# A change to a kernel

A Trainium2 kernel in raw Bass. Each change is traced through the code before it is run; then its result is given, and at the end why.

## The inputs

From the reference program:

~~~python
D_MODEL = 2048
BATCH = 1
SEQ = 256
DEPTH = 2
CHUNK = 64
GDN_HEADS = 8
GDN_HEAD_DIM = 128
GDN_WIDTH = GDN_HEADS * GDN_HEAD_DIM
GDN_CONV = 4
CONV_WIDTH = 1024
CONV_KERNEL = 31
ATT_HEADS = 8
ATT_KV_HEADS = 2
ATT_HEAD_DIM = 128
ATT_WIDTH = ATT_HEADS * ATT_HEAD_DIM
ATT_KV_WIDTH = ATT_KV_HEADS * ATT_HEAD_DIM
IDX_HEADS = 8
IDX_HEAD_DIM = 64
TOPK_MAX = 256
QBLOCK = 128
REL_BUCKETS = 32
REL_MAX_DIST = 128
N_BRANCH = 3
EPS = 1e-6
IN_SPLITS = (3 * GDN_WIDTH, GDN_WIDTH, GDN_HEADS, GDN_HEADS, 2 * CONV_WIDTH, CONV_WIDTH,
             ATT_WIDTH, ATT_KV_WIDTH, ATT_KV_WIDTH, ATT_WIDTH, IDX_HEADS * IDX_HEAD_DIM,
             IDX_HEAD_DIM, IDX_HEADS, N_BRANCH * D_MODEL)
N_IN = sum(IN_SPLITS)
kernel_name = 'hybrid_gdn_conformer_dsa_trunk'
_drawn_inputs = setup_inputs
def setup_inputs(seed: int = 0) -> dict:
    key = jax.random.key(seed)
    ks = jax.random.split(key, 24)
    d = D_MODEL
    def nrm(k, shape, scale):
        return jax.random.normal(k, shape, jnp.float32) * scale
    return {
        'x': nrm(ks[0], (BATCH, SEQ, d), 1.0),
        'c': nrm(ks[1], (BATCH, d), 1.0),
        'rel_bias': nrm(ks[2], (REL_BUCKETS, ATT_HEADS), 0.5),
        'w_ada': nrm(ks[3], (DEPTH, d, 3 * d), 0.5 * d ** -0.5),
        'b_ada': nrm(ks[4], (DEPTH, 3 * d), 0.02),
        'norm_g': 1.0 + nrm(ks[5], (DEPTH, d), 0.02),
        'w_in': nrm(ks[6], (DEPTH, d, N_IN), d ** -0.5),
        'b_gate': nrm(ks[7], (DEPTH, N_BRANCH * d), 0.02),
        'conv_a_w': nrm(ks[8], (DEPTH, GDN_CONV, 3 * GDN_WIDTH), GDN_CONV ** -0.5),
        'a_log': jnp.log(jax.random.uniform(ks[9], (DEPTH, GDN_HEADS), jnp.float32, 1.0, 16.0)),
        'dt_bias': -4.0 + nrm(ks[10], (DEPTH, GDN_HEADS), 0.5),
        'gdn_norm_g': 1.0 + nrm(ks[11], (DEPTH, GDN_HEAD_DIM), 0.02),
        'w_proj_a': nrm(ks[12], (DEPTH, GDN_WIDTH, d), GDN_WIDTH ** -0.5),
        'conv_b_w': nrm(ks[13], (DEPTH, CONV_KERNEL, CONV_WIDTH), CONV_KERNEL ** -0.5),
        'conv_b_b': nrm(ks[14], (DEPTH, CONV_WIDTH), 0.02),
        'ln_b_g': 1.0 + nrm(ks[15], (DEPTH, CONV_WIDTH), 0.02),
        'ln_b_b': nrm(ks[16], (DEPTH, CONV_WIDTH), 0.02),
        'w_proj_b': nrm(ks[17], (DEPTH, CONV_WIDTH, d), CONV_WIDTH ** -0.5),
        'q_norm_g': 1.0 + nrm(ks[18], (DEPTH, ATT_HEAD_DIM), 0.02),
        'k_norm_g': 1.0 + nrm(ks[19], (DEPTH, ATT_HEAD_DIM), 0.02),
        'w_proj_c': nrm(ks[20], (DEPTH, ATT_WIDTH, d), ATT_WIDTH ** -0.5),
        'w_out': nrm(ks[21], (DEPTH, d, d), d ** -0.5),
    }
def setup_inputs(seed=0):
    import zlib
    import numpy as np
    out = dict(_drawn_inputs(seed))
    spreads = {}
    factors = {'rel_bias': 4.21,
     'b_ada': 3.475,
     'norm_g': 7.317,
     'b_gate': 8.0,
     'gdn_norm_g': 8.0,
     'conv_b_b': 8.0,
     'ln_b_g': 8.0,
     'ln_b_b': 8.0,
     'q_norm_g': 8.0,
     'k_norm_g': 8.0}
    for name, (base, spread) in spreads.items():
        noise = np.random.default_rng([zlib.crc32(name.encode()), seed]).standard_normal(out[name].shape)
        drawn = base * np.exp(spread * noise) if base else spread * noise
        out[name] = jnp.asarray(drawn.astype(out[name].dtype))
    for name, factor in factors.items():
        out[name] = (out[name] * factor).astype(out[name].dtype)
    return out
~~~

## The kernel

This version passes the check below. Parts that the changes do not touch are left out, as marked.

~~~python
from contextlib import ExitStack
import math
import numpy as np
import concourse.bass as bass
from concourse import mybir
F32 = mybir.dt.float32
F32R = mybir.dt.float32r
ALU = mybir.AluOpType
ACT = mybir.ActivationFunctionType
AX = mybir.AxisListType
P = 128
D = 2048
T = 256
DEPTH = 2
KT = D // P
HEADS = 8
# ... lines 17 to 20 left out
TAPS_B = 31
CW = 1024
CT = CW // P
# ... lines 24 to 26 left out
BUCKETS = 32
# ... lines 28 to 30 left out
COL = {}
# ... lines 32 to 35 left out
    COL[_n] = _at
    _at += _s
N_IN = _at
MISC = IDIM + 3 * HEADS
MH = IDIM
HK = 2
GW = 512
HC = P * HK * GW
RING = 4
G_IN = KT // HK
G_PR = CT // HK
GROUPS = 2 + 1 + 1 + 4 + 6 + 2 + 2 + 2 + 12 + 12 + 4
HCL = 36 * G_IN + 12 * G_PR
# ... lines 49 to 67 left out
    def put(name, v, at=0):
# ... lines 69 to 94 left out
def trunk(nc, xt, cvec, rel_bias, w_ada, w_in, w_pa, w_pb, w_pc, w_out, params, consts, hot, out):
    ctx = ExitStack()
    with ctx:
        base = 16512
        def sb(name, kb, shape, dt=F32, off=0):
            return nc.alloc_sbuf_tensor_at(name, [P] + list(shape), dt, offset=base + int(kb * 1024) + off)
        raw = sb("raw", 0, [RING, HK, GW])
        wh = sb("wh", 16, [RING, HK, GW], F32R)
        wl = sb("wl", 32, [RING, HK, GW], F32R)
        ah = sb("ah", 48, [KT, T], F32R)
# ... lines 105 to 114 left out
        cond = tiny("cond", [KT])
        craw = tiny("craw", [KT])
        mods = tiny("mods", [2 * KT])
        gout = tiny("gout", [KT])
        gsc = tiny("gsc", [KT])
        hbg = tiny("hbg", [3 * KT])
# ... lines 121 to 134 left out
        rbt = tiny("rbt", [HEADS])
# ... lines 136 to 138 left out
        merged = sb("merged", 98, [KT, T])
# ... lines 140 to 145 left out
        pad = TAPS_B - 1
        upad = sb("upad", 170, [CT, pad + T])
# ... lines 148 to 164 left out
        glt = sb("glt", 162, [4, T])
# ... lines 166 to 184 left out
        state = sb("state", 187, [HEADS, P])
        vnew = [sb("vnew0", 191, [HEADS, P]), sb("vnew1", 94, [HEADS, P])]
        osq = sb("osq", 138, [CT, T])
        ors = sb("ors", 154, [CT, T])
# ... lines 189 to 195 stand in the diff
        hotsb = sb("hotsb", 114, [2 * T])
        rbb = sb("rbb", 116, [P])
        stage = sb("stage", 118, [2, 2 * T])
        ps = nc.alloc_psum_tensor("ps", [P, 8, 512], F32)
        pb = [ps[:, 4 + n, :] for n in range(4)]
        skew = nc.dram_tensor("skew", (HEADS, P, 2 * T), F32, kind="Internal").ap()
        x1 = nc.dram_tensor("x1", (P, KT * T), F32, kind="Internal").ap()
        sems = {}
        def sem(name):
            if name not in sems:
                sems[name] = ctx.enter_context(nc.semaphore(name))
            return sems[name]
        def c_(name, at=0, n=None):
            o, s = CON[name]
            return con[:, o + at:o + at + (n or s)]
        ident, ones = c_("ident"), c_("ones")
        def p_(layer, name, at=0, n=None):
            o, s = PAR[name]
            return par[:, layer, o + at:o + at + (n or s)]
        def spread(ap, at, shape):
            return ap.unsqueeze(at).broadcast_to(shape)
        raw_landed = [sem(f"raw_landed{n}") for n in range(RING)]
        gemm_free = [sem("gemm_free0"), sem("gemm_free1")]
# ... lines 219 to 224 stand in the diff
        GATE = {"a": 0, "b": 1, "c": 2}
        SHIFT, SCALE, GATING = 0, 1, 2
        TURN = G_IN + G_PR
        UNIT_A, UNIT_W = 4, 3
        SCALE_SIDE = UNIT_A + 3 * UNIT_W - 1
        def mod_units(layer):
            first = layer * 3 * KT
            return first, first + KT, first + 2 * KT
        def turn_units(layer, br, last):
            if br == "b":
                part = (layer, GATING, UNIT_A) if not last else (layer + 1, SHIFT, 0)
            elif br == "a":
                part = (layer + 1, SHIFT, UNIT_A) if not last else (layer + 1, SCALE, 0)
# ... lines 238 to 249 left out
        def _(sp):
            sp.dma_start(craw[:], cvec).then_inc(sem("c_landed"), 16)
            sp.dma_start(con[:], consts).then_inc(sem("con_landed"), 16)
            sp.dma_start(hotsb[0:BUCKETS, :], hot).then_inc(sem("hot_landed"), 16)
# ... lines 254 to 266 stand in the diff
                    sp.wait_ge(sem("x_done"), 4 * layer + j + 1)
                    sp.dma_start(dst.rearrange("p (k t) -> p k t", t=T)[:, 4 * j:4 * j + 4], xs[:, 4 * j:4 * j + 4]
                                 ).then_inc(sem(f"stored{j}"), 16)
                for j in range(4):
                    sp.wait_ge(sem(f"stored{j}"), 16 * (layer + 1))
            for layer in range(DEPTH):
                h0 = layer * HCL
                def stream(src, col, k0, hc, slot):
                    sp.wait_ge(sem("raw_free"), hc + 1)
                    sp.sem_inc(sem("load_issued"), 1)
                    sp.dma_start(raw[:, slot], src[layer, :, k0:k0 + HK, bass.ds(col, GW)]
                                 ).then_inc(raw_landed[slot], 16)
                def group(src, col, hc, n=G_IN, unit=None):
                    for j in range(n):
                        stream(src, col, j * HK, hc + j, j % RING)
                        if unit and j % 4 == 1:
                            unit(j // 4)
                def mod_load(l, part, kt, u, s):
                    sp.wait_ge(sem("mod_used"), u + 1)
                    sp.sem_inc(sem("load_issued"), 1)
# ... lines 287 to 305 stand in the diff
                            sp.dma_start(mraw[:, :, IDIM + HEADS:MISC],
                                         wi[layer, :, :, COL["beta"]:COL["beta"] + 2 * HEADS]
                                         ).then_inc(sem("misc_landed"), 16)
                    if name == "qc":
                        if layer > 0:
                            sp.wait_ge(sem("w_used"), h0 - 4 * G_IN + RING)
                        else:
                            for n in range(2):
                                sp.wait_ge(sem(f"skew{n}"), 16 * HEADS // 2)
# ... lines 315 to 326 left out
                for br in "cba":
                    if br == "b":
# ... lines 329 to 331 left out
                        def unit(n):
                            if n == 0:
                                sp.wait_ge(sem("o_sq"), layer + 1)
# ... lines 335 to 338 left out
                    def turn(i, last):
                        plan = turn_units(layer, br, last) if br != "c" else None
                        unit = unit2 = None
                        if plan:
                            l, part, kt = plan
                            at = passes[(part + 1) % 3] + kt
# ... lines 345 to 361 left out
                sp.wait_ge(sem("y_split"), 3 * (layer + 1))
                src = xt if layer == 0 else x1
                sp.dma_start(xs[:], src.rearrange("p (k t) -> p k t", t=T)).then_inc(sem("x_landed"), 16)
                for i in range(4):
                    unit = None
                    if layer < DEPTH - 1:
                        def unit(n):
                            for m in ((0, 1), (2,))[n]:
                                kt = UNIT_A + UNIT_W * i + m
                                mod_load(layer + 1, SCALE, kt, passes[2] + kt, kt % 2)
                    group(wo, i * GW, i * G_IN + hc, unit=unit)
                hc += 4 * G_IN
                assert hc == h0 + HCL
                if layer == DEPTH - 1:
                    store(layer)
        @block.gpsimd
        def _(pool):
            for n in range(RING):
                pool.sem_inc(sem("raw_free"), 1)
            for h in range(HEADS):
                pool.wait_ge(sem("bias_row"), h + 1)
                pool.dma_start(skew[h], stage[:, h % 2, :]).then_inc(sem(f"skew{h % 2}"), 16)
            with pool.Fori(0, DEPTH * HCL // RING) as i:
                for s in range(RING):
                    pool.wait_ge(sem("w_rounded"), i * RING + (s + 1))
                    nc.gpsimd.tensor_tensor(wl[:, s], raw[:, s], wh[:, s].bitcast(F32), ALU.subtract
                                            ).then_inc(sem("w_split"), 1)
                    pool.wait_ge(sem("w_split"), i * RING + (s + 1))
                    pool.sem_inc(sem("raw_free"), 1)
        @block.scalar
        def _(act):
            A = nc.scalar
            def tanh_half(o, i, b=0.0):
                return A.activation(o, i, ACT.Tanh, bias=b, scale=0.5)
            def pairv(pair):
                return ps[:, 2 * pair:2 * pair + 2, :].rearrange("p b (c t) -> p (b c) t", t=T)
            def rounds(hc, n, s0=0):
                for j in range(n):
                    s = (s0 + j) % RING
                    uses = hc + (j - s)
                    act.wait_ge(raw_landed[s], uses * (16 // RING) + 16)
                    act.wait_ge(sem("w_used"), hc + (j + 1))
                    A.copy(wh[:, s], raw[:, s]).then_inc(sem("w_rounded"), 1)
            def root_mean(layer):
                act.wait_ge(sem("ss_ready"), layer + 1)
                A.activation(rst[:], pb[1][:, 0:T], ACT.Sqrt, bias=epsb[:, 0:1], scale=1.0 / D
                             ).then_inc(sem("rms_ready"), 1)
            act.wait_ge(sem("c_landed"), 16)
            tanh_half(cond[:], craw[:]).then_inc(sem("cond_tanh"), 1)
            act.wait_ge(sem("x_landed"), 16)
            act.wait_ge(sem("eps_ready"), 1)
            for q in range(4):
                A.activation(merged[:, 4 * q:4 * q + 4], xs[:, 4 * q:4 * q + 4], ACT.Square
                             ).then_inc(sem("sq_ready"), 1)
# ... lines 416 to 452 stand in the diff
                    act.wait_ge(sem("w_used"), hc)
                    if n == 1:
                        act.wait_ge(sem("misc_landed"), 32 * L1)
                        A.copy(mh[:], mraw[:]).then_inc(sem("mh_ready"), 1)
                    if n == 0:
                        act.wait_ge(sem("hT_ready"), 4 * L1)
                    if n < 2:
                        A.activation(sqk[:, 4 * n:4 * n + 4], pairv(n), ACT.Square)
                        A.activation(dst, pairv(n), ACT.Copy, scale=p_(layer, "q_g")).then_inc(gemm_free[n], 1)
                    elif n == 2:
# ... lines 463 to 465 left out
                        A.copy(vt[:], ps[:, 1, :].rearrange("p (c t) -> p c t", t=T)).then_inc(gemm_free[0], 1)
                    else:
                        A.copy(dst, pairv(1)).then_inc(gemm_free[1], 1)
                act.wait_ge(sem("misc_done"), L1)
                A.copy(mrow[0:MISC, :], pb[0][0:MISC, 0:T]).then_inc(sem("mrow_ready"), 1)
                A.copy(ki[0:64, :], pb[0][0:64, 0:T]).then_inc(sem("ki_ready"), 1)
# ... lines 472 to 478 left out
                tanh_half(gt2[:], tok[:, :, HEADS:2 * HEADS]).then_inc(sem("beta_tanh"), 1)
# ... lines 480 to 484 left out
                def attend_relu(qb):
                    keys = P * (qb + 1)
                    act.wait_ge(sem("idx_done"), 2 * layer + qb + 1)
                    for bnk in range(4):
                        h = (bnk % 2) * 4 + bnk // 2
                        last = A.activation(rl[:, h:h + 3:2, 0:keys],
                                            pb[bnk].rearrange("p (c t) -> p c t", t=T)[:, :, 0:keys], ACT.Relu)
                    last.then_inc(sem("relu_ready"), 1)
                def attend_exp(qb):
                    keys = P * (qb + 1)
                    act.wait_ge(sem("max_ready"), 2 * layer + qb + 1)
                    for h in range(HEADS):
                        last = A.activation(probs[:, h, 0:keys], probs[:, h, 0:keys], ACT.Exp, bias=mx[:, h:h + 1],
                                            accum_out=ssum[:, h:h + 1])
                    last.then_inc(sem("exp_ready"), 1)
# ... lines 500 to 503 left out
                def attend_pt(qb):
                    act.wait_ge(sem("pt_done"), 2 * layer + qb + 1)
                    for kt in range(qb + 1):
                        last = A.copy(pt[:, kt, :, :],
                                      ps[:, 4 + 2 * kt:6 + 2 * kt, :].rearrange("p b (c t) -> p (b c) t", t=P))
                    last.then_inc(sem("pt_ready"), 1)
# ... lines 510 to 518 left out
                def norm_rs(n):
# ... lines 520 to 523 left out
                    A.activation(nsq[n % 2][:], nsq[n % 2][:], ACT.Exp, scale=-0.5).then_inc(sem("nrs_ready"), 1)
                steps = [attend_relu, attend_exp, attend_pt, attend_out]
                for n in range(8):
# ... lines 527 to 546 left out
                    if 1 <= n <= 6:
                        act.wait_ge(sem("conv_a"), 6 * layer + n)
                        tanh_half(ctan[:], cacc[:]).then_inc(sem("conv_a_tanh"), 1)
                    if n >= 6:
                        act.wait_ge(sem("w_used"), hc)
# ... lines 552 to 556 left out
                    act.wait_ge(sem("w_used"), i * TURN + (at + G_IN))
# ... lines 558 to 595 left out
                    act.wait_ge(sem("w_used"), used)
# ... lines 597 to 618 left out
                A.activation(ors[:], ps[:, 4:8, :].rearrange("p b (c t) -> p (b c) t", t=T), ACT.Sqrt,
                             bias=epsb[:, 0:1], scale=1.0 / P).then_inc(sem("o_rms"), 1)
                rounds(hc + 1, 3, 1)
                act.wait_ge(sem("ln_out"), L1)
                tanh_half(lnt[:], ub[:]).then_inc(sem("yb_tanh"), 1)
# ... lines 624 to 627 left out
                act.wait_ge(sem("w_used"), proj_end)
                A.copy(yh[:], ub[:]).then_inc(sem("yh_ready"), 1)
# ... lines 630 to 638 left out
                act.wait_ge(sem("w_used"), hc)
                A.copy(yh[:], qg).then_inc(sem("yh_ready"), 1)
# ... lines 641 to 646 left out
                for q in range(3):
                    act.wait_ge(sem("merge_done"), 12 * layer + 9 + q)
                    A.copy(ah[:, 4 * q:4 * q + 4], merged[:, 4 * q:4 * q + 4]).then_inc(sem("mgh_ready"), 1)
                rounds(hc + 3 * TURN + G_IN, G_PR)
                act.wait_ge(sem("merge_done"), 12 * L1)
                A.copy(ah[:, 12:16], merged[:, 12:16]).then_inc(sem("mgh_ready"), 1)
# ... lines 653 to 661 left out
                if layer < DEPTH - 1:
                    act.wait_ge(sem("x_done"), 4 * L1)
                    A.activation(merged[:, 12:16], xs[:, 12:16], ACT.Square).then_inc(sem("sq_ready"), 1)
                assert hc == L1 * HCL
        @block.tensor
        def _(pe):
            M = nc.tensor
            def three(o, ls, rs, last, start):
                (lh, ll), (rh, rr) = ls, rs
                M.matmul(o, lh, rh, start=start, stop=False, skip_group_check=True)
                M.matmul(o, lh, rr, start=False, stop=False, skip_group_check=True)
                return M.matmul(o, ll, rh, start=False, stop=last, skip_group_check=True)
            def gemm(hc, gn, pair, act_, n=G_IN, kv=False, before=None, quarter=None):
                pe.wait_ge(gemm_free[pair], gn + 1)
                for j in range(n):
                    if quarter and j % 2 == 0:
                        pe.wait_ge(sem(quarter[0]), quarter[1] + j // 2 + 1)
                    pe.wait_ge(sem("w_split"), hc + (j + 1))
                    s = j % RING
                    for k in range(HK):
# ... lines 682 to 685 left out
                        for ct in range(4):
                            o = ps[:, 2 * pair + ct // 2, (ct % 2) * T:(ct % 2 + 1) * T]
                            last = kt == n * HK - 1
                            start = kt == 0 and ct % 2 == 0
                            if kv and ct >= 2:
                                tt = ct - 2
                                mm = three(o, (mv[0][:, tt * P:(tt + 1) * P], mv[1][:, tt * P:(tt + 1) * P]),
                                           (wh[:, s, k, T:2 * T], wl[:, s, k, T:2 * T]), last, start)
                            else:
# ... lines 695 to 700 stand in the diff
                pe.sem_inc(gemm_free[n], 1)
            pe.wait_ge(sem("con_landed"), 16)
            def sum_squares(layer, q):
                pe.wait_ge(sem("sq_ready"), 4 * layer + q + 1)
                for kt in range(4 * q, 4 * q + 4):
                    mm = M.matmul(pb[1][:, 0:T], ones, merged[:, kt], start=kt == 0, stop=kt == KT - 1)
                if q == 3:
# ... lines 708 to 720 stand in the diff
                                  ones[:, 0:1], start=True, stop=True)
                mm.then_inc(sem("mod_summed"), 1)
            H = (ah, al)
            Y = (yh, yl)
# ... lines 725 to 744 stand in the diff
                group(1, H)
                pe.wait_ge(sem("misc_split"), L1)
                pe.wait_ge(sem("mods_ready"), L1)
                pe.wait_ge(sem("ub_ready"), L1)
                for kt in range(KT):
                    mm = three(pb[0][0:MISC, 0:T], (mh[:, kt], ml[:, kt]), (ah[:, kt], al[:, kt]),
                               kt == KT - 1, kt == 0)
                mm.then_inc(sem("misc_done"), 1)
                def turn_misc():
                    pe.wait_ge(sem("mrow_ready"), L1)
                    for tt in range(TT):
                        mm = M.transpose(pb[1][:, tt * MISC:(tt + 1) * MISC], mrow[0:MISC, tt * P:(tt + 1) * P],
                                         c_("ident", 0, MISC)[0:MISC, :])
                    mm.then_inc(sem("misc_turned"), 1)
# ... lines 759 to 767 left out
                def index_scores(qb):
# ... lines 769 to 776 left out
                    for h in range(IH):
                        r = slice(64 * (h % 2), 64 * (h % 2) + 64)
                        o = pb[2 * (h % 2) + h // 4][:, (h // 2 % 2) * T:(h // 2 % 2) * T + keys]
                        mm = M.matmul(o, qi[r, h // 2, qb * P:(qb + 1) * P], ki[r, 0:keys], start=True, stop=True)
                    mm.then_inc(sem("idx_done"), 1)
                def logits(qb):
# ... lines 783 to 790 left out
                    for h in range(HEADS):
                        o = pb[h // 2][:, (h % 2) * T:(h % 2) * T + keys]
                        mm = M.matmul(o, qk[:, h, qb * P:(qb + 1) * P], qk[:, 8 + h // 4, 0:keys], start=True,
                                      stop=True)
                    mm.then_inc(sem("logits_done"), 1)
                def turn_probs(qb):
# ... lines 797 to 799 left out
                    for kt in range(qb + 1):
                        for h in range(HEADS):
                            mm = M.transpose(ps[:, 4 + 2 * kt + h // 4, (h % 4) * P:(h % 4 + 1) * P],
                                             probs[:, h, kt * P:(kt + 1) * P], ident)
                    mm.then_inc(sem("pt_done"), 1)
                def values(qb):
                    pe.wait_ge(sem("pt_ready"), 2 * layer + qb + 1)
                    for kv in range(KVH):
                        for kt in range(qb + 1):
                            mm = M.matmul(ps[:, 4 + kv, :], vt[:, kt, kv * P:(kv + 1) * P],
                                          pt[:, kt, 4 * kv:4 * kv + 4, :].rearrange("p h t -> p (h t)"),
                                          start=kt == 0, stop=kt == qb)
                    mm.then_inc(sem("pv_done"), 1)
                steps = [index_scores, logits, turn_probs, values]
                def norm_sums(n):
# ... lines 815 to 817 left out
                    for b in range(2):
                        mm = M.matmul(pb[2 + b], ones, nsq[n % 2][:, 2 * b:2 * b + 2].rearrange("p c t -> p (c t)"),
                                      start=True, stop=True)
                    mm.then_inc(sem("norm_ss"), 1)
# ... lines 822 to 889 left out
                def ln_sum():
# ... lines 891 to 893 left out
                    mm.then_inc(sem("ln_sum"), 1)
                def ln_var():
# ... lines 896 to 898 left out
                    mm.then_inc(sem("ln_var"), 1)
                def scan_w(c):
# ... lines 901 to 905 left out
                    mm.then_inc(sem("scan_w"), 1)
                def scan_o(c):
# ... lines 908 to 913 left out
                    for h in range(HEADS):
# ... lines 915 to 917 left out
                        mm = M.matmul(o, vnew[c % 2][:, h], aT[:, h, tt, r], start=c == 0, stop=True)
                    mm.then_inc(sem("scan_o"), 1)
                    if c < NCH - 1:
                        for h in range(HEADS):
                            mm = M.matmul(ps[:, 4 + h // 4, (h % 4) * P:(h % 4 + 1) * P],
                                          kdec[:, h, tt * P:(tt + 1) * P], vnew[c % 2][:, h], start=True, stop=True)
                        mm.then_inc(sem("scan_k"), 1)
                def o_sums():
                    pe.wait_ge(sem("o_sq"), L1)
                    for b in range(4):
                        mm = M.matmul(pb[b], ones, osq[:, 2 * b:2 * b + 2].rearrange("p c t -> p (c t)"),
                                      start=True, stop=True)
                    mm.then_inc(sem("o_ss"), 1)
# ... lines 931 to 942 left out
                gn = [gn[0] + 4, gn[1] + 4]
# ... lines 944 to 951 left out
                gn = [gn[0] + 4, gn[1] + 4]
# ... lines 953 to 972 left out
        def _(dve):
# ... lines 974 to 976 left out
            def pairv(pair):
                return ps[:, 2 * pair:2 * pair + 2, :].rearrange("p b (c t) -> p (b c) t", t=T)
            V.memset(epsb[:, 0:1], EPS)
# ... lines 980 to 987 stand in the diff
                dve.sem_inc(sem(name), 1)
            dve.wait_ge(sem("cond_tanh"), 1)
            V.scalar_tensor_tensor(cond[:], cond[:], 1.0, craw[:], ALU.add, ALU.mult)
            V.drain()
            V.tensor_scalar(cond[:], cond[:], 0.5, None, ALU.mult)
            def normed_x():
                dve.wait_ge(sem("rms_ready"), 1)
                V.reciprocal(rst[:], rst[:])
                V.drain()
# ... lines 997 to 1015 stand in the diff
                side = acc[:, which].rearrange("p (b n) -> p b n", b=4)
                wide = ps[:, 4:8, :]
                V.scalar_tensor_tensor(wide if UNIT_A <= kt < last else side,
                                       modw[s][:].rearrange("p (b n) -> p b n", b=4), cond[:, kt:kt + 1],
                                       wide if UNIT_A < kt <= last else side, ALU.mult, ALU.add
                                       ).then_inc(sem("mod_used"), 1)
            def mods_from(layer, part):
# ... lines 1023 to 1051 stand in the diff
                        V.drain()
                    for kt in range(4 * q, 4 * q + 4):
# ... lines 1054 to 1067 stand in the diff
                        for ct in range(4 * half, 4 * half + 4):
                            o = ps[:, 4 + ct // 2, (ct % 2) * T:(ct % 2 + 1) * T]
                            back = pad - n
                            w = p_(layer, "conv_b", ct * TAPS_B + back, 1)
                            if n == 0:
                                V.tensor_scalar(o, upad[:, ct, back:back + T], w, None, ALU.mult)
                            else:
                                V.scalar_tensor_tensor(o, upad[:, ct, back:back + T], w, o, ALU.mult, ALU.add)
                        V.drain()
                def conv_b_out(half):
                    for ct in range(4 * half, 4 * half + 4):
# ... lines 1079 to 1084 stand in the diff
                conv_b_out(0)
                conv_b(1, 0, CONV_MISC)
                dve.wait_ge(sem("mh_ready"), L1)
                V.tensor_tensor(ml[:], mraw[:], mh[:].bitcast(F32), ALU.subtract).then_inc(sem("misc_split"), 1)
# ... lines 1089 to 1164 left out
                def conv_a(i):
                    dve.wait_ge(sem("w_used"), hc + (i + 1) * G_IN)
# ... lines 1167 to 1177 left out
                    last.then_inc(gemm_free[i % 2], 1)
# ... lines 1179 to 1217 left out
                    dve.wait_ge(sem("w_used"), i * TURN + (at + TURN))
# ... lines 1219 to 1321 left out
                def scan_s(c):
                    dve.wait_ge(sem("scan_k"), 3 * layer + c + 1)
                    for h in range(HEADS):
                        dk = ps[:, 4 + h // 4, (h % 4) * P:(h % 4 + 1) * P]
                        if c == 0:
                            last = V.tensor_copy(state[:, h], dk)
                        else:
                            last = V.scalar_tensor_tensor(state[:, h], state[:, h], elast[:, h, c:c + 1], dk,
                                                          ALU.mult, ALU.add)
                    last.then_inc(sem("scan_s"), 1)
# ... lines 1332 to 1384 left out
                def turn_mods(i, br, last):
                    plan = turn_units(layer, br, last)
                    if plan:
                        l, part, kt = plan
                        at = passes[(part + 1) % 3] + kt
# ... lines 1390 to 1392 left out
                        for n in range(4):
                            mod_unit(k0 + (kt + n), k0 + (at + n), n % 2, 0 if part == GATING else 1 - part)
                for i in range(3):
                    turn_mods(i, "b", False)
                    merge(i, hc, 12 * layer + 4, False)
                turn_mods(3, "b", True)
                merge(3, hc, 12 * layer + 4, False)
# ... lines 1400 to 1406 stand in the diff
                last_layer = layer == DEPTH - 1
                for i in range(3):
                    turn_mods(i, "a", False)
                    merge(i, hc, 12 * layer + 8, False)
                turn_mods(3, "a", True)
                def merged_low(q):
                    dve.wait_ge(sem("mgh_ready"), 4 * layer + q + 1)
                    V.tensor_tensor(al[:, 4 * q:4 * q + 4], merged[:, 4 * q:4 * q + 4],
                                    ah[:, 4 * q:4 * q + 4].bitcast(F32), ALU.subtract
                                    ).then_inc(sem("merged_split"), 1)
                for q in range(3):
                    merged_low(q)
                merge(3, hc, 12 * layer + 8, False)
# ... lines 1420 to 1426 stand in the diff
                    if not last_layer:
                        for kt in range(UNIT_A + UNIT_W * j, UNIT_A + UNIT_W * (j + 1)):
                            mod_unit(kt, passes[2] + kt, kt % 2, 0, SCALE_SIDE)
                    hc += G_IN
                    dve.wait_ge(sem("w_used"), hc)
                    for ct in range(4):
                        n = 4 * j + ct
                        o = ps[:, 2 * (j % 2) + ct // 2, (ct % 2) * T:(ct % 2 + 1) * T]
                        last = V.scalar_tensor_tensor(xs[:, n], o, gout[:, n:n + 1], xs[:, n], ALU.mult, ALU.add)
                    last.then_inc(gemm_free[j % 2], 1)
# ... lines 1437 to 1453 left out
              "b_gate": by_channel(b_gate, 3 * KT), "conv_a": taps(conv_a_w, 24), "conv_b": taps(conv_b_w, CT),
# ... lines 1455 to 1472 left out
~~~

## The check

Each version is built for the chip and then run in the instruction-level simulator with its race detector on. The run must end, and the outputs must be finite and agree with the reference within bounds. A version can fail by a data race, a semaphore race, a deadlock, NaN or inf, wrong values, a read of memory that it has not written, or a refusal by the build. The simulator fills memory that was never written with NaN and refuses most reads of bytes that still belong to an earlier tile.

## Change 1, to the kernel above

~~~diff
--- before.py
+++ after.py
@@ -189,7 +189,7 @@
         lst = sb("lst", 170, [2, T])
         lnt = sb("lnt", 122, [CT, T])
         xs = sb("xs", 130, [KT, T])
-        adaw = [sb(f"adaw{n}", at, [D]) for n, at in enumerate((154, 162, 187, 195))]
+        adaw = [sb(f"adaw{n}", at, [4, GW]) for n, at in enumerate((154, 162, 187, 195))]
         modw = [sb("modw0", 146, [D]), sb("modw1", 162, [D])]
         acc = sb("acc", 170, [2, D])
         rst = sb("rst", 146, [T])
@@ -219,6 +219,7 @@
         ada_landed = [sem(f"ada_landed{n}") for n in range(4)]
         mod_landed = [sem(f"mod_landed{n}") for n in range(2)]
         wi = w_in.rearrange("l (k p) n -> l p k n", p=P)
+        wa = w_ada.rearrange("l (k p) n -> l p k n", p=P)
         wo = w_out.rearrange("l (k p) n -> l p k n", p=P)
         wp = {"a": w_pa.rearrange("l (k p) n -> l p k n", p=P), "b": w_pb.rearrange("l (k p) n -> l p k n", p=P),
               "c": w_pc.rearrange("l (k p) n -> l p k n", p=P)}
@@ -254,13 +255,14 @@
             sp.dma_start(rbt[0:BUCKETS, :], rel_bias).then_inc(sem("rb_landed"), 16)
             sp.dma_start(xs[:], xt.rearrange("p (k t) -> p k t", t=T)).then_inc(sem("x_landed"), 16)
             sp.dma_start(par[:], params).then_inc(sem("par_landed"), 16)
-            for part in (SHIFT, SCALE):
-                with sp.Fori(0, KT // 4) as j:
-                    for s in range(4):
-                        sp.wait_ge(sem("ada_used"), j * 4 + (part * KT + s + 1))
-                        sp.sem_inc(sem("load_issued"), 1)
-                        sp.dma_start(adaw[s][:], w_ada[0, bass.ds((j * 4 + s) * P, P), part * D:(part + 1) * D]
-                                     ).then_inc(ada_landed[s], 16)
+            def ada_quarter(q):
+                for part in (SHIFT, SCALE):
+                    for j in range(4):
+                        n = 8 * q + 4 * part + j
+                        if n >= 4:
+                            sp.wait_ge(sem("ada_used"), n - 3)
+                        sp.dma_start(adaw[j][:], wa[0, :, 4 * j:4 * j + 4, part * D + q * GW:part * D + (q + 1) * GW]
+                                     ).then_inc(ada_landed[j], 16)
             def store(layer):
                 dst = out if layer == DEPTH - 1 else x1
                 for j in range(4):
@@ -287,19 +289,30 @@
                     sp.dma_start(modw[s][:], w_ada[l, bass.ds(kt * P, P), part * D:(part + 1) * D]
                                  ).then_inc(mod_landed[s], 16)
                 hc = h0
-                for i in range(2):
-                    group(wi, i * GW + COL["glu"], hc)
-                    if i == 0 and layer > 0:
-                        store(layer - 1)
-                    group(wi, i * GW + (COL["glu"] + CW), hc + G_IN)
-                    hc += 2 * G_IN
+                first, second = COL["glu"], COL["glu"] + CW
+                if layer == 0:
+                    for q in range(4):
+                        ada_quarter(q)
+                        for col in (first, second, first + GW):
+                            for j in range(2 * q, 2 * q + 2):
+                                stream(wi, col, j * HK, hc, hc % RING)
+                                hc += 1
+                    group(wi, second + GW, hc)
+                    hc += G_IN
+                else:
+                    for i in range(2):
+                        group(wi, first + i * GW, hc)
+                        if i == 0:
+                            store(layer - 1)
+                        group(wi, second + i * GW, hc + G_IN)
+                        hc += 2 * G_IN
                 for name, n in (("qc", 2), ("kc", 1), ("qi", 1)):
                     for g in range(n):
                         group(wi, COL[name] + g * GW, hc)
                         hc += G_IN
                         if name == "qc" and g == 0:
                             if layer == 0:
-                                sp.wait_ge(sem("ada_used"), 4 + 2 * KT)
+                                sp.wait_ge(sem("ada_used"), 32)
                             sp.dma_start(mraw[:, :, 0:IDIM + HEADS],
                                          wi[layer, :, :, COL["ki"]:COL["ki"] + IDIM + HEADS]
                                          ).then_inc(sem("misc_landed"), 16)
@@ -416,37 +429,59 @@
             root_mean(0)
             act.wait_ge(sem("rb_landed"), 16)
             act.wait_ge(sem("con_landed"), 16)
-            for h in range(HEADS):
-                if h:
-                    act.wait_ge(sem("bias_mm"), h)
-                A.activation(rbb[0:BUCKETS, :], ones[0:BUCKETS, :], ACT.Copy, scale=rbt[0:BUCKETS, h:h + 1]
-                             ).then_inc(sem("rbb_ready"), 1)
-                act.wait_ge(sem("bias_mm"), h + 1)
-                if h >= 2:
-                    act.wait_ge(sem(f"skew{h % 2}"), 16 * (h // 2))
-                A.copy(stage[:, h % 2, :], pb[2 + h % 2]).then_inc(sem("bias_row"), 1)
+            def bias_rows(h0):
+                for h in range(h0, h0 + 2):
+                    if h:
+                        act.wait_ge(sem("bias_mm"), h)
+                    A.activation(rbb[0:BUCKETS, :], ones[0:BUCKETS, :], ACT.Copy, scale=rbt[0:BUCKETS, h:h + 1]
+                                 ).then_inc(sem("rbb_ready"), 1)
+                    act.wait_ge(sem("bias_mm"), h + 1)
+                    if h >= 2:
+                        act.wait_ge(sem(f"skew{h % 2}"), 16 * (h // 2))
+                    A.copy(stage[:, h % 2, :], pb[2]).then_inc(sem("bias_row"), 1)
+            bias_rows(0)
             act.sem_inc(sem("prep_wT"), 1)
             for layer in range(DEPTH):
                 L1 = layer + 1
                 hc = layer * HCL
-                if layer > 0:
+                def h_high(q):
+                    act.wait_ge(sem("h_ready"), 4 * layer + q + 1)
+                    A.copy(ah[:, 4 * q:4 * q + 4], merged[:, 4 * q:4 * q + 4]).then_inc(sem("hh_ready"), 1)
+                if layer == 0:
+                    for q in range(4):
+                        rounds(hc, 2, hc % RING)
+                        h_high(q)
+                        rounds(hc + 2, 4, (hc + 2) % RING)
+                        hc += 6
+                        if q < 3:
+                            bias_rows(2 * q + 2)
+                    rounds(hc, RING)
+                    hc += RING
+                    act.wait_ge(sem("w_used"), hc)
+                    A.copy(glt[:], pairv(0)).then_inc(gemm_free[0], 1)
+                    tanh_half(pairv(1), pairv(1)).then_inc(sem("glt_ready"), 1)
+                    rounds(hc, 2)
+                    act.wait_ge(sem("glt_free"), 2)
+                    A.copy(glt[:], pairv(2)).then_inc(sem("glu_moved"), 1)
+                    rounds(hc + 2, G_IN - 2, 2)
+                    hc += G_IN
+                    act.wait_ge(sem("w_used"), hc)
+                    tanh_half(pairv(3), pairv(3)).then_inc(sem("glt_ready"), 1)
+                else:
                     root_mean(layer)
                     rounds(hc, RING)
-                for q in range(4):
-                    act.wait_ge(sem("h_ready"), 4 * layer + q + 1)
-                    A.copy(ah[:, 4 * q:4 * q + 4], merged[:, 4 * q:4 * q + 4]).then_inc(sem("hh_ready"), 1)
-                    if layer == 0 and q < 2:
-                        rounds(hc + 2 * q, 2, 2 * q)
-                hc += RING
-                for i in range(2):
-                    rounds(hc, G_IN)
-                    act.wait_ge(sem("w_used"), hc + G_IN)
-                    act.wait_ge(sem("glt_free"), 2 * layer + i + 1)
-                    A.copy(glt[:], pairv(0)).then_inc(gemm_free[0], 1)
-                    rounds(hc + G_IN, G_IN)
-                    hc += 2 * G_IN
-                    act.wait_ge(sem("w_used"), hc)
-                    tanh_half(pairv(1), pairv(1)).then_inc(sem("glt_ready"), 1)
+                    for q in range(4):
+                        h_high(q)
+                    hc += RING
+                    for i in range(2):
+                        rounds(hc, G_IN)
+                        act.wait_ge(sem("w_used"), hc + G_IN)
+                        act.wait_ge(sem("glt_free"), 2 * layer + i + 1)
+                        A.copy(glt[:], pairv(0)).then_inc(gemm_free[0], 1)
+                        rounds(hc + G_IN, G_IN)
+                        hc += 2 * G_IN
+                        act.wait_ge(sem("w_used"), hc)
+                        tanh_half(pairv(1), pairv(1)).then_inc(sem("glt_ready"), 1)
                 for n, dst in enumerate((qk[:, 0:4], qk[:, 4:8], None, qi[:])):
                     rounds(hc, G_IN)
                     hc += G_IN
@@ -695,6 +730,19 @@
                                 c = slice(ct * P, (ct + 1) * P)
                                 mm = three(o, (wh[:, s, k, c], wl[:, s, k, c]), mv, last, start)
                     mm.then_inc(sem("w_used"), 1)
+            def part_gemm(hc, pair, act_, kt0, kts, n):
+                for kt in range(kt0, kt0 + kts):
+                    j = hc + (kt - kt0) // HK
+                    if kt % HK == 0:
+                        pe.wait_ge(sem("w_split"), j + 1)
+                    s, k = j % RING, kt % HK
+                    for ct in range(4):
+                        o = ps[:, 2 * pair + ct // 2, (ct % 2) * T:(ct % 2 + 1) * T]
+                        c = slice(ct * P, (ct + 1) * P)
+                        mm = three(o, (wh[:, s, k, c], wl[:, s, k, c]), (act_[0][:, kt], act_[1][:, kt]),
+                                   kt == n * HK - 1, kt == 0 and ct % 2 == 0)
+                    if k == HK - 1:
+                        mm.then_inc(sem("w_used"), 1)
             for n in range(RING):
                 pe.sem_inc(sem("w_used"), 1)
             for n in range(2):
@@ -708,13 +756,23 @@
                     mm.then_inc(sem("ss_ready"), 1)
             for q in range(4):
                 sum_squares(0, q)
+            def bias_products(h0):
+                for h in range(h0, h0 + 2):
+                    pe.wait_ge(sem("rbb_ready"), h + 1)
+                    if h:
+                        pe.wait_ge(sem("bias_row"), h)
+                    M.matmul(pb[2], rbb[0:BUCKETS, :], hotsb[0:BUCKETS, :], start=True, stop=True
+                             ).then_inc(sem("bias_mm"), 1)
+            def ada_sum(q, part):
+                pe.wait_ge(sem("ada_summed"), 2 * q + part + 1)
+                if part == 0:
+                    pe.wait_ge(sem("bias_row"), 2 * q + 2)
+                for j in range(4 * q, 4 * q + 4):
+                    mm = M.matmul(pb[2][:, part * KT + j:part * KT + j + 1], acc[:, part, j * P:(j + 1) * P],
+                                  ones[:, 0:1], start=True, stop=True)
+                mm.then_inc(sem("ada_turned"), 1)
             pe.wait_ge(sem("hot_landed"), 16)
-            for h in range(HEADS):
-                pe.wait_ge(sem("rbb_ready"), h + 1)
-                if h >= 2:
-                    pe.wait_ge(sem("bias_row"), h - 1)
-                M.matmul(pb[2 + h % 2], rbb[0:BUCKETS, :], hotsb[0:BUCKETS, :], start=True, stop=True
-                         ).then_inc(sem("bias_mm"), 1)
+            bias_products(0)
             def mod_sum(part, half):
                 for j in range(KT):
                     mm = M.matmul(pb[0][:, part * KT + j:part * KT + j + 1], acc[:, half, j * P:(j + 1) * P],
@@ -725,20 +783,33 @@
             for layer in range(DEPTH):
                 L1 = layer + 1
                 hc = layer * HCL
-                gn = [layer * GROUPS // 2] * 2
+                gn = [layer * (GROUPS // 2 - 1)] * 2
                 def group(pair, act_, n=G_IN, **kw):
                     nonlocal hc
                     gemm(hc, gn[pair], pair, act_, n, **kw)
                     hc += n
                     gn[pair] += 1
                 if layer == 0:
-                    for part in (SHIFT, SCALE):
-                        pe.wait_ge(sem("ada_used"), 4 + (part + 1) * KT)
-                        mod_sum(part, part)
-                group(0, H, quarter=("hT_ready", 4 * layer))
-                group(1, H)
-                group(0, H)
-                group(1, H)
+                    for n in range(2):
+                        pe.wait_ge(gemm_free[n], 1)
+                    for q in range(4):
+                        for part in (SHIFT, SCALE):
+                            ada_sum(q, part)
+                        pe.wait_ge(sem("hT_ready"), q + 1)
+                        for pair in range(3):
+                            part_gemm(hc, pair, H, 4 * q, 4, G_IN)
+                            hc += 2
+                        if q < 3:
+                            bias_products(2 * q + 2)
+                    pe.wait_ge(sem("bias_row"), HEADS)
+                    part_gemm(hc, 3, H, 0, KT, G_IN)
+                    hc += G_IN
+                    gn = [1, 1]
+                else:
+                    group(0, H, quarter=("hT_ready", 4 * layer))
+                    group(1, H)
+                    group(0, H)
+                    group(1, H)
                 group(0, H)
                 group(1, H)
                 group(0, H, kv=True)
@@ -980,8 +1051,6 @@
             V.memset(epsb[:, 1:2], 4 * EPS)
             V.memset(epsb[:, 2:3], P * EPS)
             done("eps_ready")
-            for n in range(4):
-                dve.sem_inc(sem("ada_used"), 1)
             for n in range(2):
                 dve.sem_inc(sem("mod_used"), 1)
             for name in ("glt_free", "gate_free", "zt_free"):
@@ -997,19 +1066,21 @@
                 for q in range(4):
                     V.tensor_tensor(merged[:, 4 * q:4 * q + 4], xs[:, 4 * q:4 * q + 4],
                                     spread(rst[:], 1, [P, 4, T]), ALU.mult)
-            for part in (SHIFT, SCALE):
-                V.memset(acc[:, part], 0.0)
-                with dve.Fori(0, KT // 4) as j:
-                    for s in range(4):
-                        V.drain()
-                        dve.wait_ge(ada_landed[s], j * 16 + 16 * (part * 4 + 1))
-                        V.scalar_tensor_tensor(acc[:, part], adaw[s][:], cond[:, bass.ds(j * 4 + s, 1)],
-                                               acc[:, part], ALU.mult, ALU.add).then_inc(sem("ada_used"), 1)
-                if part == SHIFT:
-                    normed_x()
-            dve.wait_ge(sem("par_landed"), 16)
-            dve.wait_ge(sem("con_landed"), 16)
-            V.tensor_scalar(hbg[:], p_(0, "b_gate"), 0.5, None, ALU.mult)
+            def ada_part(q, part):
+                wide, side = pb[3], acc[:, part, q * GW:(q + 1) * GW]
+                for kt in range(KT):
+                    j, m = kt // 4, kt % 4
+                    if m == 0:
+                        dve.wait_ge(ada_landed[j], 16 * (2 * q + part + 1))
+                    o = wide if kt < KT - 1 else side
+                    if kt == 0:
+                        u = V.tensor_scalar(o, adaw[j][:, m], cond[:, kt:kt + 1], None, ALU.mult)
+                    else:
+                        u = V.scalar_tensor_tensor(o, adaw[j][:, m], cond[:, kt:kt + 1], wide, ALU.mult, ALU.add)
+                    if m == 3:
+                        u.then_inc(sem("ada_used"), 1)
+                    V.drain()
+                dve.sem_inc(sem("ada_summed"), 1)
             def mod_unit(kt, u, s, which, last=KT - 1):
                 V.drain()
                 dve.wait_ge(mod_landed[s], (u - s) * 8 + 16)
@@ -1023,29 +1094,48 @@
                 dst = gout[:] if part == GATING else mods[:, part * KT:(part + 1) * KT]
                 return V.tensor_tensor(dst, pb[0][:, part * KT:(part + 1) * KT],
                                        p_(layer, "b_ada", part * KT, KT), ALU.add)
+            def layer_mods(layer):
+                dve.wait_ge(sem("mod_summed"), 3 * layer - 1)
+                mods_from(layer, SCALE).then_inc(sem("mods_ready"), 1)
+                V.drain()
+                V.scalar_tensor_tensor(gsc[:], mods[:, KT:2 * KT], 1.0, p_(layer, "norm_g"), ALU.add, ALU.mult)
+                V.drain()
+                dve.wait_ge(sem("rms_ready"), layer + 1)
+                V.reciprocal(rst[:], rst[:])
+                V.drain()
+            def quarter_mods(q):
+                part = slice(4 * q, 4 * q + 4)
+                dve.wait_ge(sem("ada_turned"), 2 * q + 2)
+                for n in (SHIFT, SCALE):
+                    at = n * KT + 4 * q
+                    last = V.tensor_tensor(mods[:, at:at + 4], pb[2][:, at:at + 4], p_(0, "b_ada", at, 4), ALU.add)
+                if q == 3:
+                    last.then_inc(sem("mods_ready"), 1)
+                V.drain()
+                V.scalar_tensor_tensor(gsc[:, part], mods[:, KT + 4 * q:KT + 4 * q + 4], 1.0,
+                                       p_(0, "norm_g", 4 * q, 4), ALU.add, ALU.mult)
+                V.drain()
             for layer in range(DEPTH):
                 L1 = layer + 1
                 hc = layer * HCL + RING
                 passes = mod_units(layer)
                 if layer > 0:
                     V.tensor_scalar(hbg[:], p_(layer, "b_gate"), 0.5, None, ALU.mult)
-                dve.wait_ge(sem("mod_summed"), 3 * layer + 2)
-                if layer == 0:
-                    mods_from(layer, SHIFT)
-                mods_from(layer, SCALE).then_inc(sem("mods_ready"), 1)
-                V.drain()
-                V.scalar_tensor_tensor(gsc[:], mods[:, KT:2 * KT], 1.0, p_(layer, "norm_g"), ALU.add, ALU.mult)
-                V.drain()
-                if layer > 0:
-                    dve.wait_ge(sem("rms_ready"), L1)
-                    V.reciprocal(rst[:], rst[:])
-                    V.drain()
+                    layer_mods(layer)
                 def h_low(q):
                     dve.wait_ge(sem("hh_ready"), 4 * layer + q + 1)
                     V.tensor_tensor(al[:, 4 * q:4 * q + 4], merged[:, 4 * q:4 * q + 4],
                                     ah[:, 4 * q:4 * q + 4].bitcast(F32), ALU.subtract).then_inc(sem("hT_ready"), 1)
                 for q in range(4):
-                    if layer > 0:
+                    if layer == 0:
+                        ada_part(q, SHIFT)
+                        if q == 0:
+                            normed_x()
+                            dve.wait_ge(sem("par_landed"), 16)
+                            dve.wait_ge(sem("con_landed"), 16)
+                        ada_part(q, SCALE)
+                        quarter_mods(q)
+                    else:
                         for kt in range(4 * q, 4 * q + 4):
                             V.scalar_tensor_tensor(merged[:, kt], xs[:, kt], gsc[:, kt:kt + 1], rst[:], ALU.mult,
                                                    ALU.mult)
@@ -1054,14 +1144,20 @@
                         m = V.tensor_scalar(merged[:, kt], merged[:, kt], gsc[:, kt:kt + 1] if layer == 0 else 1.0,
                                             mods[:, kt:kt + 1], ALU.mult, ALU.add)
                     m.then_inc(sem("h_ready"), 1)
-                    if q:
+                    if layer == 0:
+                        h_low(q)
+                    elif q:
                         h_low(q - 1)
-                h_low(3)
+                if layer > 0:
+                    h_low(3)
                 V.memset(upad[:, :, 0:pad], 0.0)
                 def glu(i):
                     dve.wait_ge(sem("glt_ready"), 2 * layer + i + 1)
-                    V.scalar_tensor_tensor(upad[:, 4 * i:4 * i + 4, pad:], pairv(1), 1.0, glt[:], ALU.add, ALU.mult
-                                           ).then_inc(gemm_free[1], 1)
+                    pair = 3 if layer == 0 and i else 1
+                    u = V.scalar_tensor_tensor(upad[:, 4 * i:4 * i + 4, pad:], pairv(pair), 1.0, glt[:], ALU.add,
+                                               ALU.mult)
+                    if pair == 1:
+                        u.then_inc(gemm_free[1], 1)
                     done("glt_free")
                 def conv_b(half, n0, n1):
                     for n in range(n0, n1):
@@ -1079,6 +1175,8 @@
                         V.tensor_scalar(ub[:, ct], ps[:, 4 + ct // 2, (ct % 2) * T:(ct % 2 + 1) * T], 0.5,
                                         p_(layer, "conv_bb", ct, 1), ALU.mult, ALU.add)
                 glu(0)
+                if layer == 0:
+                    dve.wait_ge(sem("glu_moved"), 1)
                 conv_b(0, 0, CONV_EARLY)
                 glu(1)
                 conv_b(0, CONV_EARLY, TAPS_B)
@@ -1400,7 +1498,7 @@
                 hc += 4 * TURN
                 dve.wait_ge(sem("yh_ready"), 3 * layer + 3)
                 V.tensor_tensor(yl[:], qg, yh[:].bitcast(F32), ALU.subtract).then_inc(sem("y_split"), 1)
-                dve.wait_ge(sem("mod_summed"), 3 * layer + 3)
+                dve.wait_ge(sem("mod_summed"), 3 * layer + 1)
                 mods_from(layer, GATING)
                 V.drain()
                 V.tensor_scalar(gout[:], gout[:], 0.5, None, ALU.mult)
@@ -1420,7 +1518,7 @@
                 merged_low(3)
                 hc += 4 * TURN
                 if not last_layer:
-                    dve.wait_ge(sem("mod_summed"), 3 * layer + 4)
+                    dve.wait_ge(sem("mod_summed"), 3 * layer + 2)
                     mods_from(layer + 1, SHIFT)
                 dve.wait_ge(sem("x_landed"), 16 * (L1 + 1))
                 for j in range(4):
~~~

### Trace

1. The hunks in order.
 - `adaw` becomes `[4, GW]` per slot: the same 8 KiB, at offsets 154, 162, 187 and 195.
 - A view `wa` of `w_ada` is added.
 - SP: the `Fori` loads become `ada_quarter(q)`, with `ada_used` and `ada_landed`.
 - SP: layer 0's glu streams interleave with `ada_quarter`. The `mraw` wait becomes `ada_used` 32.
 - ACT: the 8-row bias loop becomes `bias_rows(h0)`, two rows per call, on `pb[2]`. Layer 0 rounds go in quarters, and `glt` and tanh use pairs 0 to 3.
 - PE: `part_gemm`, `bias_products` and `ada_sum` are added, and the `gn` base changes.
 - DVE: `ada_part` accumulates in `pb[3]`. `quarter_mods`, `layer_mods`, the glu pair choice and the `glu_moved` wait are added.
 - DVE: three `mod_summed` thresholds change.
 - The Pool block lies between hunks and is not altered.

2. Slots of `adaw`. Is a slot overwritten before it is used? Load n goes to slot j = n % 4 and waits `sp.wait_ge(sem("ada_used"), n - 3)`. For n=4 the value is 1, so load 0's four products are done. For n=31 it is 28, so load 27 is done. DVE waits `16 * (2 * q + part + 1)` on `ada_landed[j]`: q=0 SHIFT needs 16, and q=3 SCALE needs 128, the eighth load of that slot. DVE increments once per j, 32 in all, which matches the `mraw` wait. This closes.

3. `ada_part` operands. `wide` is bank 7, and the last step reads `wide` and writes the slice of `acc`. Each instruction has one PSUM tensor input, which the Trainium skill on PSUM allows. kt=0 writes `wide` with `tensor_scalar`, so the removed memset is not missed. A drain stands between steps and before `dve.sem_inc(sem("ada_summed"), 1)`. PE then reads 512 columns j*P for j=4q..4q+3, exactly q*GW to (q+1)*GW. Nothing is unwritten.

4. Bank 6 (`pb[2]`) has bias products, `ada_sum` results, an ACT reader and a DVE reader. `ada_sum(q, SHIFT)` waits `bias_row` 2q+2, so ACT has copied the earlier rows. DVE reads after `ada_turned` 2q+2. The next `bias_products` sits behind `pe.wait_ge(sem("hT_ready"), q + 1)`, whose increment follows `quarter_mods(q)` on DVE. Successive bias products wait `bias_row` h. Bank 6 closes. Bank 7 is taken by pair 3 only after `hT_ready` 4, after the last `ada_part`, so it closes too.

5. Accumulation of pairs 0, 1 and 2 across quarters. `start` is `kt == 0 and ct % 2 == 0`, one clear per bank, and each pair has its own two banks. Other banks' `first_mm` does not touch them. Bank 5 held the sum of squares, read by `root_mean` before `rms_ready`, hence before `hT_ready` 1. Closed.

6. Progress of ACT, PE, Pool and SP in the first quarter. ACT runs `bias_rows(0)`: rows 0 and 1, so `bias_row` reaches 2. Then it does `rounds(hc, 2, hc % RING)`, `h_high(0)`, and `rounds(hc + 2, 4, ...)`, that is chunks 2, 3, 4 and 5. Only after that comes `bias_rows(2)`, which would raise `bias_row` to 3.

7. Can chunk 4 be rounded before that? `rounds` waits `act.wait_ge(raw_landed[s], uses * (16 // RING) + 16)`: hc=2, j=2, s=0, uses=4, so 32 is needed, the second load of slot 0. SP issues that load after `sp.wait_ge(sem("raw_free"), hc + 1)` with hc=4, so `raw_free` must be 5. Pool gives 4 at its start. The fifth comes from its split loop, after `w_split` 1.

8. When does Pool enter that loop? Its stream is printed whole:
 `for h in range(HEADS):`
 `pool.wait_ge(sem("bias_row"), h + 1)`
 `pool.dma_start(skew[h], ...)`
 and only then `with pool.Fori(0, DEPTH * HCL // RING) as i:`. Pool passes h=0 and h=1 on `bias_row` 1 and 2. At h=2 it waits for 3 and cannot go on to the split loop; waits and DMA starts execute in the order of the one Pool instruction stream.

9. Is there another producer of `raw_free`, `w_split` or `bias_row`? In the printed code, `raw_free` is raised in Pool's initial `for n in range(RING)` and inside the `Fori`. `w_split` is raised only on Pool's subtraction. `bias_row` is raised only by `A.copy(stage[:, h % 2, :], pb[2])` in `bias_rows`. No other engine's printed lines increment them.

10. The same wait reached through PE: chunk 4 also needs `w_used` 5, that is the initial 4 plus PE finishing chunk 0. `part_gemm` waits `pe.wait_ge(sem("w_split"), j + 1)`, and `w_split` is still 0. So PE halts at its first glu product, ACT halts at chunk 4, SP halts at stream 4 and Pool halts at `bias_row` 3. The cycle is Pool (wants row 2) to ACT (wants chunk 4) to Pool (must split chunk 0).

11. Was the former order free of this cycle? There ACT made all eight rows before `prep_wT` and before any `rounds`, so Pool finished its eight DMAs first. The row loop needed only PE and the skew DMAs. The new split of the row loop moves rows 2 to 7 behind rounding that needs the split loop. A different timing does not help, since every wait in the cycle needs an increment lying behind another blocked wait.

12. Remaining counts. `gn` for layer 1: `GROUPS` is 48, so the base is 23. Layer 0 skips one `gemm_free` turn per pair: glu(1) on pair 3 gives no increment, and pair 2's move raises `glu_moved` instead. This is consistent. `mod_summed` falls by two throughout because `ada_sum` raises `ada_turned`: layer 0 GATING waits 1, next SHIFT waits 2, and layer 1 SCALE waits 3*1-1=2. That last value would be passed before SCALE's own sum if SCALE is a third one; the PE lines that raise it are left out, so it is left undecided.

13. Weighing. No memory fault was found in the opening part. The wait cycle of steps 6 to 10 is certain on every schedule, lies in the first quarter of layer 0, and comes before any later threshold matters. The forecast is a hang: Pool waits for `bias_row` 3 while ACT, PE and SP wait on Pool's splits.

Verdict before the run: it deadlocks (chance of passing: 3 in 100).

### Result

The version failed with a data race.

~~~text
RaceCondition: Single-core race (core 0)
READ(cond_56) without proper synchronization with prior op WRITE(cond_56) which is DVE instruction #5, but this READ is only synchronized with DVE instructions through #4.
Prior Instruction I-17802 : DVE TensorScalarPtr out=[dt.float32@cond_56_set:[[16, 128], [1, 16]]] in=[dt.float32@cond_56_set:[[16, 128], [1, 16]], 0.5] op0=AluOpType.mult reverse0=False op1=AluOpType.bypass reverse1=False apply_transpose=False is_tensor_scalar_addr=False is_scalar_tensor_tensor=False is_tensor_tensor_scan=False negate_second_output=False 
Current Instruction I-17804 : DVE TensorScalarPtr wait:S[ada_landed0]>=16 out=[dt.float32@ps_set+3584:[[4096, 128], [1, 512]]] in=[dt.float32@adaw0_134_set:[[2048, 128], [1, 512]], dt.float32@cond_56_set:[[16, 128], [1, 1]]] op0=AluOpType.mult reverse0=False op1=AluOpType.bypass reverse1=False apply_transpose=False is_tensor_scalar_addr=False is_scalar_tensor_tensor=False is_tensor_tensor_scan=False negate_second_output=False 
~~~

## Trying a fix

DVE I-17804, the kt=0 product of `ada_part(0, SHIFT)`, reads `cond` without synchronization with I-17802, DVE #5, which halves `cond`; only #4 is covered. The former drain before each product stood between them; `ada_part` drains after each. A drain behind the halving must order it, once for all products.

Three other faults wait. Steps 6 to 10's cycle holds: Pool must split chunks 0 to 5 between rows 1 and 2, so its printed stream has to follow ACT's pairs and sixes. The change deletes layer 0's `hbg` write, while the remaining one needs `layer > 0`. Step 12 left `layer_mods` open: two early increments went, so 3 * 1 + 2 = 5 becomes 3, but the change waits for 2, which the layer-1 SHIFT sum already reaches.

~~~diff
--- before.py
+++ after.py
@@ -392,14 +392,20 @@
             for n in range(RING):
                 pool.sem_inc(sem("raw_free"), 1)
-            for h in range(HEADS):
-                pool.wait_ge(sem("bias_row"), h + 1)
-                pool.dma_start(skew[h], stage[:, h % 2, :]).then_inc(sem(f"skew{h % 2}"), 16)
-            with pool.Fori(0, DEPTH * HCL // RING) as i:
+            def split(s, count):
+                pool.wait_ge(sem("w_rounded"), count)
+                nc.gpsimd.tensor_tensor(wl[:, s], raw[:, s], wh[:, s].bitcast(F32), ALU.subtract
+                                        ).then_inc(sem("w_split"), 1)
+                pool.wait_ge(sem("w_split"), count)
+                pool.sem_inc(sem("raw_free"), 1)
+            for q in range(4):
+                for h in range(2 * q, 2 * q + 2):
+                    pool.wait_ge(sem("bias_row"), h + 1)
+                    pool.dma_start(skew[h], stage[:, h % 2, :]).then_inc(sem(f"skew{h % 2}"), 16)
+                for n in range(6 * q, 6 * q + 6):
+                    split(n % RING, n + 1)
+            lead = 24
+            with pool.Fori(0, (DEPTH * HCL - lead) // RING) as i:
                 for s in range(RING):
-                    pool.wait_ge(sem("w_rounded"), i * RING + (s + 1))
-                    nc.gpsimd.tensor_tensor(wl[:, s], raw[:, s], wh[:, s].bitcast(F32), ALU.subtract
-                                            ).then_inc(sem("w_split"), 1)
-                    pool.wait_ge(sem("w_split"), i * RING + (s + 1))
-                    pool.sem_inc(sem("raw_free"), 1)
+                    split(s, i * RING + (lead + s + 1))
         @block.scalar
         def _(act):
@@ -1060,4 +1066,5 @@
             V.drain()
             V.tensor_scalar(cond[:], cond[:], 0.5, None, ALU.mult)
+            V.drain()
             def normed_x():
                 dve.wait_ge(sem("rms_ready"), 1)
@@ -1096,5 +1103,5 @@
                                        p_(layer, "b_ada", part * KT, KT), ALU.add)
             def layer_mods(layer):
-                dve.wait_ge(sem("mod_summed"), 3 * layer - 1)
+                dve.wait_ge(sem("mod_summed"), 3 * layer)
                 mods_from(layer, SCALE).then_inc(sem("mods_ready"), 1)
                 V.drain()
@@ -1134,4 +1141,5 @@
                             dve.wait_ge(sem("par_landed"), 16)
                             dve.wait_ge(sem("con_landed"), 16)
+                            V.tensor_scalar(hbg[:], p_(0, "b_gate"), 0.5, None, ALU.mult)
                         ada_part(q, SCALE)
                         quarter_mods(q)
~~~

The drain orders `cond` before every product. Pool now takes two rows, then six splits, four times, as ACT supplies them; 24 chunks leave 648, or 162 turns of four, and the counts continue at 25. `hbg` is written before later drains, and 3 matches the third sum. The main risks are left-out waits on `load_issued`, which the change raises less often, or on `prep_wT`, raised earlier, and tiles sharing addresses with `stage`. Passing is somewhat likelier than not. Chance of passing: 66 in 100.

The patched version passed the check.

The patched version passed the check; it was not run on a chip. The drain cures the race. One pass does not separate the other three hunks. Splits of chunks 6, 12 and 18 now stand behind a pair of skew DMAs on Pool. "Its printed stream has to follow" is too strong: the DMAs could leave Pool's queue instead. The `mod_summed` count rests partly on left-out PE lines, and the lines that read `hbg` are left out too.

## Why change 1 failed

The deciding rule comes from the message and the Trainium skill's page on VectorE: program order on one engine does not make a read-after-write safe. In the passing kernel the line `V.drain()` that opened each trip of the removed loop protected the first product.

On trn2 the product could read stale values as well. That page measured a `[P,1]` scalar operand, written by `tensor_reduce`, read stale in the very next DVE op when no semaphore stood between. Here a late `ada_landed` would hide it; not run.

The trace in hindsight. Step 3 missed the race. It wrote "A drain stands between steps", checked kt against kt+1, and never asked what stood before kt=0. It cleared the PSUM operand and the memset but did not ask who last wrote `cond`. Its "Each instruction has one PSUM tensor input" is also inexact: the kt=0 product has none.

The cycle of steps 6 to 10 holds by the printed waits. It was not seen in a run: the race came on the first product of `ada_part`, and the patched version interleaves Pool's skew DMAs with its splits.

Step 12's "falls by two throughout" is false of `mod_summed`: `3 * layer + 2` less two is `3 * layer`, and change 1 waits for one less. It left that value undecided, although the removed line points to 3 for layer 1. The trace did not visit the removed layer 0 write of `hbg`. The patched version mends both; neither fault was run alone.

Step 13 carried the miss of step 3 forward: the opening part did hold a memory fault, and the run reported that race, not the hang of the forecast.

To carry over. When a loop that drains before each vector instruction is replaced by one that drains after, check what the first trip reads, scalar operands included, against every earlier vector write that no drain or wait has yet covered.
